# Reworked prologue start (first loads, first weight split, gate matmul order) and row-sum-of-squares reduction moved to split fp32r operands

A Trainium2 kernel in Tile, reviewed for correctness before it was run.

## The reference

~~~python
import jax, jax.numpy as jnp
from jax import lax
import numpy as np
D_MODEL = 1024
BATCH = 1
SEQ = 512
DEPTH = 1
A_HEADS = 8
A_HEAD_DIM = 64
A_WIDTH = A_HEADS * A_HEAD_DIM
MOBA_BLOCK = 256
MOBA_TOPK = 3
MOBA_QCHUNK = 32
ROPE_THETA = 10000.0
B_HEADS = 4
B_HEAD_DIM = 128
B_WIDTH = B_HEADS * B_HEAD_DIM
MLSTM_CHUNK = 64
CONV_WIDTH = 4
D_FF = ((8 * D_MODEL + 3 * 256 - 1) // (3 * 256)) * 256
NORM_EPS = 1e-6
IN_SIZES = [A_WIDTH, A_WIDTH, A_WIDTH,
            2 * B_WIDTH,
            B_WIDTH, B_WIDTH,
            B_HEADS, B_HEADS,
            D_MODEL, D_MODEL]
IN_WIDTH = sum(IN_SIZES)
IN_SPLITS = [int(s) for s in np.cumsum(IN_SIZES)[:-1]]
kernel_name = "moba_mlstm_gated_hybrid"
def rms_norm(x, g):
    xf = x.astype(jnp.float32)
    y = xf * lax.rsqrt(jnp.mean(xf * xf, axis=-1, keepdims=True) + NORM_EPS)
    return (y * g.astype(jnp.float32)).astype(x.dtype)
def rope(x, pos):
    half = x.shape[-1] // 2
    inv = ROPE_THETA ** (-jnp.arange(half, dtype=jnp.float32) / half)
    ang = pos.astype(jnp.float32)[:, None] * inv[None, :]
    cos, sin = jnp.cos(ang), jnp.sin(ang)
    xf = x.astype(jnp.float32)
    x1, x2 = xf[..., :half], xf[..., half:]
    return jnp.concatenate([x1 * cos - x2 * sin, x2 * cos + x1 * sin], axis=-1).astype(x.dtype)
def causal_depthwise_conv(x, w):
    width, chans = w.shape
    return lax.conv_general_dilated(
        x, w[:, None, :].astype(x.dtype), window_strides=(1,),
        padding=((width - 1, 0),), dimension_numbers=('NWC', 'WIO', 'NWC'),
        feature_group_count=chans)
def moba_attention(q, k, v):
    bn, nh, s, dh = q.shape
    nb = -(-s // MOBA_BLOCK)
    sp = nb * MOBA_BLOCK
    pad = ((0, 0), (0, 0), (0, sp - s), (0, 0))
    q, k, v = jnp.pad(q, pad), jnp.pad(k, pad), jnp.pad(v, pad)
    kb = k.reshape(bn, nh, nb, MOBA_BLOCK, dh)
    vb = v.reshape(bn, nh, nb, MOBA_BLOCK, dh)
    scale = dh ** -0.5
    topk = min(MOBA_TOPK, nb - 1)
    nq = sp // MOBA_QCHUNK
    qc = jnp.moveaxis(q.reshape(bn, nh, nq, MOBA_QCHUNK, dh), 2, 0)
    starts = jnp.arange(nq) * MOBA_QCHUNK
    if topk > 0:
        kmean = kb.astype(jnp.float32).mean(axis=3)
        gate = jnp.einsum('bhsd,bhnd->bhsn', q.astype(jnp.float32), kmean)
        q_blk = jnp.arange(sp) // MOBA_BLOCK
        past = jnp.arange(nb)[None, :] < q_blk[:, None]
        gate = jnp.where(past, gate, -jnp.inf)
        top_val, top_idx = lax.top_k(gate, topk)
        valid = jnp.isfinite(top_val)
        idx_c = jnp.moveaxis(top_idx.reshape(bn, nh, nq, MOBA_QCHUNK, topk), 2, 0)
        val_c = jnp.moveaxis(valid.reshape(bn, nh, nq, MOBA_QCHUNK, topk), 2, 0)
        xs = (qc, starts, idx_c, val_c)
    else:
        xs = (qc, starts)
    bi = jnp.arange(bn)[:, None, None, None]
    hi = jnp.arange(nh)[None, :, None, None]
    def attend_chunk(args):
        qi, start = args[0], args[1]
        blk = start // MOBA_BLOCK
        k_own = lax.dynamic_index_in_dim(kb, blk, axis=2, keepdims=False)
        v_own = lax.dynamic_index_in_dim(vb, blk, axis=2, keepdims=False)
        qpos = start + jnp.arange(MOBA_QCHUNK)
        kpos = blk * MOBA_BLOCK + jnp.arange(MOBA_BLOCK)
        causal = kpos[None, :] <= qpos[:, None]
        s_own = jnp.einsum('bhqd,bhkd->bhqk', qi, k_own).astype(jnp.float32) * scale
        s_own = jnp.where(causal, s_own, -jnp.inf)
        if topk > 0:
            idx_i, valid_i = args[2], args[3]
            k_sel = kb[bi, hi, idx_i]
            v_sel = vb[bi, hi, idx_i]
            s_sel = jnp.einsum('bhqd,bhqrkd->bhqrk', qi, k_sel).astype(jnp.float32) * scale
            s_sel = jnp.where(valid_i[..., None], s_sel, -jnp.inf)
            s_sel = s_sel.reshape(bn, nh, MOBA_QCHUNK, topk * MOBA_BLOCK)
            p = jax.nn.softmax(jnp.concatenate([s_sel, s_own], axis=-1), axis=-1).astype(v.dtype)
            p_sel = p[..., :topk * MOBA_BLOCK].reshape(bn, nh, MOBA_QCHUNK, topk, MOBA_BLOCK)
            return (jnp.einsum('bhqrk,bhqrkd->bhqd', p_sel, v_sel)
                    + jnp.einsum('bhqk,bhkd->bhqd', p[..., topk * MOBA_BLOCK:], v_own))
        p = jax.nn.softmax(s_own, axis=-1).astype(v.dtype)
        return jnp.einsum('bhqk,bhkd->bhqd', p, v_own)
    out = lax.map(attend_chunk, xs)
    return jnp.moveaxis(out, 0, 2).reshape(bn, nh, sp, dh)[:, :, :s]
def mlstm_chunkwise(q, k, v, i_pre, f_pre):
    bn, nh, s, d = q.shape
    L = MLSTM_CHUNK
    nc = s // L
    f32 = jnp.float32
    q = q.astype(f32)
    k = k.astype(f32) * (d ** -0.5)
    v = v.astype(f32)
    log_f = jax.nn.log_sigmoid(f_pre.astype(f32))
    log_i = i_pre.astype(f32)
    def chunks(a):
        return jnp.moveaxis(a.reshape(bn, nh, nc, L, *a.shape[3:]), 2, 0)
    tri = jnp.tril(jnp.ones((L, L), dtype=bool))
    def step(carry, xs):
        C, n, m = carry
        qc, kc, vc, ic, fc = xs
        b = jnp.cumsum(fc, axis=-1)
        dmat = jnp.where(tri, b[..., :, None] - b[..., None, :] + ic[..., None, :], -jnp.inf)
        m_inter = b + m[..., None]
        m_t = jnp.maximum(m_inter, dmat.max(axis=-1))
        sc = jnp.einsum('bhtd,bhsd->bhts', qc, kc) * jnp.exp(dmat - m_t[..., None])
        w_inter = jnp.exp(m_inter - m_t)
        num = (jnp.einsum('bhts,bhse->bhte', sc, vc)
               + w_inter[..., None] * jnp.einsum('bhtd,bhde->bhte', qc, C))
        den = sc.sum(axis=-1) + w_inter * jnp.einsum('bhtd,bhd->bht', qc, n)
        h = num / jnp.maximum(jnp.abs(den), jnp.exp(-m_t))[..., None]
        b_tot = b[..., -1]
        g = b_tot[..., None] - b + ic
        m_new = jnp.maximum(b_tot + m, g.max(axis=-1))
        w_c = jnp.exp(b_tot + m - m_new)
        w_s = jnp.exp(g - m_new[..., None])
        C = w_c[..., None, None] * C + jnp.einsum('bhs,bhsd,bhse->bhde', w_s, kc, vc)
        n = w_c[..., None] * n + jnp.einsum('bhs,bhsd->bhd', w_s, kc)
        return (C, n, m_new), h
    init = (jnp.zeros((bn, nh, d, d), f32), jnp.zeros((bn, nh, d), f32), jnp.zeros((bn, nh), f32))
    _, hs = lax.scan(step, init, (chunks(q), chunks(k), chunks(v), chunks(log_i), chunks(log_f)))
    return jnp.moveaxis(hs, 0, 2).reshape(bn, nh, s, d)
def setup_inputs(seed: int = 0) -> dict:
    key = jax.random.key(seed)
    ks = jax.random.split(key, 16)
    nrm = jax.random.normal
    f32 = jnp.float32
    return {
        "x": nrm(ks[0], (BATCH, SEQ, D_MODEL), f32),
        "norm_mix_g": 1.0 + 0.02 * nrm(ks[1], (DEPTH, D_MODEL), f32),
        "w_in": nrm(ks[2], (DEPTH, D_MODEL, IN_WIDTH), f32) * D_MODEL ** -0.5,
        "conv_w": nrm(ks[3], (DEPTH, CONV_WIDTH, 2 * B_WIDTH), f32) * CONV_WIDTH ** -0.5,
        "b_igate": 0.1 * nrm(ks[4], (DEPTH, B_HEADS), f32),
        "b_fgate": jnp.linspace(3.0, 6.0, B_HEADS, dtype=f32)[None, :] + 0.1 * nrm(ks[5], (DEPTH, B_HEADS), f32),
        "mlstm_norm_g": 1.0 + 0.02 * nrm(ks[6], (DEPTH, B_WIDTH), f32),
        "w_proj_a": nrm(ks[7], (DEPTH, A_WIDTH, D_MODEL), f32) * A_WIDTH ** -0.5,
        "w_proj_b": nrm(ks[8], (DEPTH, B_WIDTH, D_MODEL), f32) * B_WIDTH ** -0.5,
        "w_out": nrm(ks[9], (DEPTH, D_MODEL, D_MODEL), f32) * D_MODEL ** -0.5,
        "norm_ffn_g": 1.0 + 0.02 * nrm(ks[10], (DEPTH, D_MODEL), f32),
        "w_gate_up": nrm(ks[11], (DEPTH, D_MODEL, 2 * D_FF), f32) * D_MODEL ** -0.5,
        "w_down": nrm(ks[12], (DEPTH, D_FF, D_MODEL), f32) * D_FF ** -0.5,
        "norm_final_g": 1.0 + 0.02 * nrm(ks[13], (D_MODEL,), f32),
    }
def reference(x, norm_mix_g, w_in, conv_w, b_igate, b_fgate, mlstm_norm_g, w_proj_a, w_proj_b,
              w_out, norm_ffn_g, w_gate_up, w_down, norm_final_g):
    bn, s, _ = x.shape
    pos = jnp.arange(s)
    def to_heads(t, nh):
        return t.reshape(bn, s, nh, -1).transpose(0, 2, 1, 3)
    h = x
    for l in range(DEPTH):
        u = rms_norm(h, norm_mix_g[l])
        z = u @ w_in[l]
        qa, ka, va, qk_b, vb, ob, ib, fb, ga, gb = jnp.split(z, IN_SPLITS, axis=-1)
        qa = rope(to_heads(qa, A_HEADS), pos)
        ka = rope(to_heads(ka, A_HEADS), pos)
        ya = moba_attention(qa, ka, to_heads(va, A_HEADS))
        ya = ya.transpose(0, 2, 1, 3).reshape(bn, s, A_WIDTH)
        qk_b = jax.nn.silu(causal_depthwise_conv(qk_b, conv_w[l]))
        qb, kb_ = jnp.split(qk_b, 2, axis=-1)
        i_pre = (ib + b_igate[l].astype(ib.dtype)).transpose(0, 2, 1)
        f_pre = (fb + b_fgate[l].astype(fb.dtype)).transpose(0, 2, 1)
        hb = mlstm_chunkwise(to_heads(qb, B_HEADS), to_heads(kb_, B_HEADS), to_heads(vb, B_HEADS),
                             i_pre, f_pre)
        hb = hb * lax.rsqrt(jnp.mean(hb * hb, axis=-1, keepdims=True) + NORM_EPS)
        hb = hb.transpose(0, 2, 1, 3).reshape(bn, s, B_WIDTH) * mlstm_norm_g[l].astype(jnp.float32)
        yb = (jax.nn.sigmoid(ob.astype(jnp.float32)) * hb).astype(u.dtype)
        merged = (jax.nn.sigmoid(ga) * (ya @ w_proj_a[l])
                  + jax.nn.sigmoid(gb) * (yb @ w_proj_b[l]))
        h = h + merged @ w_out[l]
        u = rms_norm(h, norm_ffn_g[l])
        g, up = jnp.split(u @ w_gate_up[l], 2, axis=-1)
        h = h + (jax.nn.silu(g) * up) @ w_down[l]
    return rms_norm(h, norm_final_g)
_drawn_inputs = setup_inputs
def setup_inputs(seed=0):
    import zlib
    import numpy as np
    out = dict(_drawn_inputs(seed))
    spreads = {}
    factors = {'norm_mix_g': 4.548,
     'b_igate': 64.0,
     'mlstm_norm_g': 21.373,
     'norm_ffn_g': 4.1,
     'norm_final_g': 7.515}
    for name, (base, spread) in spreads.items():
        noise = np.random.default_rng([zlib.crc32(name.encode()), seed]).standard_normal(out[name].shape)
        drawn = base * np.exp(spread * noise) if base else spread * noise
        out[name] = __import__('jax').numpy.asarray(drawn.astype(out[name].dtype))
    for name, factor in factors.items():
        out[name] = (out[name] * factor).astype(out[name].dtype)
    return out
~~~

## The kernel before

This version passed the check below.

Parts that the change does not touch are left out, as marked.

~~~python
from contextlib import ExitStack
import numpy as np
import concourse.bass as bass
import concourse.tile as tile
from concourse import mybir
from concourse._compat import with_exitstack
F32 = mybir.dt.float32
F32R = mybir.dt.float32r
BF16 = mybir.dt.bfloat16
AF = mybir.ActivationFunctionType
ALU = mybir.AluOpType
AX = mybir.AxisListType.X
P = 128
S = 512
D = 1024
KT = D // P
AH = 8
BH = 4
DFF = 2816
FT = DFF // P
EPS = 1e-6
NEG = -1e30
NEGM = -3e38
SETS = {AF.Exp: 6, AF.Ln: 6, AF.Silu: 18, AF.Sigmoid: 2}
QA, KA, VA, QKB, VB, OB, IB, FB, GA, GB = 0, 512, 1024, 1536, 2560, 3072, 3584, 3588, 3592, 4616
G1, G2, G3, CV, MG, GBIAS = 0, 8, 16, 24, 56, 60
NV = 61
NWARM = 9
C_ID, C_TRI, C_HM, C_MM = 0, 128, 256, 260
NC_ = C_MM + 128
RS = [slice(0, 512), slice(512, 896), slice(896, 1280), slice(1280, 1792)]
RW = 1792
KR = [(0, slice(0, 512)), (1, slice(0, 384)), (2, slice(0, 256)), (2, slice(256, 384))]
WO = (0, 4, 1, 5, 2, 6, 3, 7)
# ... lines 35 to 48 left out
UNITS = _unit_order()
NGEN = len(UNITS)
NG = 5
DS_AFTER = {4: 0, 8: 1, 12: 2, 16: 3, 21: 4}
H_OFF, L_OFF, S_OFF, U_OFF, E_OFF, O_OFF, D_OFF, S4_OFF, R_OFF, RD_OFF = 1800, 800, 3800, 0, 3000, 1500, 1500, 10000, 1440, 1360
PRE = 120
ITEMS = []
# ... lines 56 to 60 left out
def hybrid_layer_kernel(ctx: ExitStack, tc, xT, wall, wgu, wds, wdl, g3v, vecs, wgates, consts, rope, out):
    nc = tc.nc
    V, A, T = nc.vector, nc.scalar, nc.tensor
    NA, NA4, NR, NR1, NW = 34, 7, 7, 3, 10
    NX = 2
    cst = ctx.enter_context(tc.tile_pool(name="cst", bufs=1))
    act = ctx.enter_context(tc.tile_pool(name="act", bufs=NA))
    sm = ctx.enter_context(tc.tile_pool(name="sm", bufs=6))
    psum = ctx.enter_context(tc.tile_pool(name="ps", bufs=2, space=bass.MemoryType.PSUM))
    dram = ctx.enter_context(tc.tile_pool(name="dr", bufs=1, space=bass.MemoryType.DRAM))
# ... lines 71 to 74 left out
    def slot(dt=F32, name="a"):
        return act.tile([P, S], dt, name=nm(name), tag="A")
    def slot4(dt=F32, name="f"):
        return act.tile([P, 4, S], dt, name=nm(name), tag="A4", bufs=NA4)
    def blk(dt=F32, name="b", raw=False):
        t = dict(tag="R", bufs=NR) if raw else dict(tag="W", bufs=NW)
        return act.tile([P, 2 * S], dt, name=nm(name), **t)
    def blk2(dt=F32, name="b", raw=False):
        return blk(dt, name, raw).rearrange("p (x c) -> p x c", x=2)
    def mmb():
        return psum.tile([P, S], F32, name=nm("mm"), tag="mm", bufs=3)
    def sb():
        return psum.tile([P, S], F32, name=nm("s"), tag="S", bufs=3)
    def accb():
        return psum.tile([P, S], F32, name=nm("acc"), tag="acc", bufs=2)
    def small(shape, name="sm", dt=F32):
        return sm.tile(shape, dt, name=nm(name), tag="sm%d" % shape[-1])
    f = lambda t: t.bitcast(F32)
    ph = {"set": None, "load": None, "ins": [], "manual": True}
    raw_ins = lambda i: getattr(i, "ins", i)
    def table(set_id):
        if ph["set"] == set_id:
# ... lines 97 to 104 left out
    def act_(out_, in_, func, **kw):
# ... lines 106 to 113 left out
        return i
    def split_hl(src, name="h", dst=None):
        h, l = dst or (slot(F32R, name + "h"), slot(F32R, name + "l"))
        act_(h, src, AF.Copy)
        V.tensor_tensor(l, src, f(h), op=ALU.subtract)
        return h, l
    quads = {}
    def pair4(key, i):
        if i % 2 == 0:
            quads[key] = slot4(F32R, key)
        o = 2 * (i % 2)
        return quads[key][:, o, :], quads[key][:, o + 1, :]
    raw = {}
    whl = {}
    wstate = {"pair": 0, "split": 0}
    NU = len(UNITS)
    LOOK = 2
    def load_pair():
        p = wstate["pair"]
        if p * 2 >= NU:
            return
        for u in (2 * p, 2 * p + 1):
            raw[u] = blk(name="raw", raw=True)
            nc.sync.dma_start(raw[u], wall[u])
        wstate["pair"] += 1
    def split_unit():
        u = wstate["split"]
        wstate["split"] += 1
        whl[u] = split_hl(raw.pop(u), dst=(blk(F32R, "wh"), blk(F32R, "wl")))
        if u % 2 == 1:
            load_pair() if u < NGEN - 4 else st["load"]()
    def mm3(ps, wh, wl, wk, rh, rl, start, stop):
        n = len(wk)
        for j, k in enumerate(wk):
            c = slice(k * P, (k + 1) * P)
            T.matmul(ps, wh[:, c], rh[j], start=start and j == 0, stop=False)
            T.matmul(ps, wl[:, c], rh[j], start=False, stop=False)
            T.matmul(ps, wh[:, c], rl[j], start=False, stop=stop and j == n - 1)
    man = ExitStack()
    man.enter_context(tc.manual_schedule())
    warm = cst.tile([P, 1], F32, name="warm")
    V.memset(warm, 1.0)
    table(SETS[AF.Exp])
    act_(warm, warm, AF.Copy)
    zero = cst.tile([P, S], BF16, name="zero")
    V.memset(zero, 0.0)
    wps = sb()
    for _ in range(NWARM):
        T.matmul(wps, zero[:, 0:P], zero, start=True, stop=True)
    vec = cst.tile([P, NV], F32, name="vec")
    nc.scalar.dma_start(vec, vecs)
    t0 = [slot4(name="raw0") for _ in range(2)]
    xs = [slot(name="x") for _ in range(KT)]
    for k in range(KT):
        for j in (0, 2) if k == 0 else (0,):
            c = slice(j * P, (j + 2) * P if k == 0 else S)
            nc.sync.dma_start(t0[k // 4][:, k % 4, c], wall[k // 2, :, (k % 2) * S : (k % 2 + 1) * S][:, c])
            if j == 0:
                nc.sync.dma_start(xs[k], xT[k])
    wstate["pair"] = 2
    wstate["split"] = 4
    load_pair()
    con = cst.tile([P, NC_], F32, name="con")
    nc.sync.dma_start(con, consts)
    gw = slot(name="gw").rearrange("p (k c) -> p k c", c=64)
    nc.sync.dma_start(gw, wgates)
    cosr, sinr = slot(name="cos"), slot(name="sin")
    nc.sync.dma_start(cosr, rope[0])
    nc.sync.dma_start(sinr, rope[1])
    col = lambda i: vec[:, i : i + 1]
    ident = con[:, C_ID : C_ID + P]
    ones = cst.tile([P, P], F32, name="ones")
    V.memset(ones, 1.0)
    epsc = cst.tile([P, 1], F32, name="epsc")
    V.memset(epsc, EPS)
    onesr = cst.tile([P, P], F32R, name="onesr")
    V.tensor_copy(onesr, ones)
    pos = [0]
    zqk = {}
    uh, ul = [], []
    ssum = {}
    def add_sq(key, src, k):
        if k == 0:
            ssum[key] = slot(name="sq")
            act_(ssum[key], src, AF.Square)
            return
        s = slot(name="sq")
        act_(s, src, AF.Square)
        V.tensor_tensor(ssum[key], ssum[key], s, op=ALU.add)
    gws = []
    def split_gw():
        for j in range(2):
            t = slot(F32R, "gws").rearrange("p (k x c) -> p k x c", k=4, x=2)
            split_hl(gw[:, 4 * j : 4 * j + 4, :], dst=(t[:, :, 0, :], t[:, :, 1, :]))
            gws.extend(t[:, k] for k in range(4))
    w0h, w0l = ([slot4(F32R, "w0") for _ in range(2)] for _ in range(2))
    ps0 = [mmb(), mmb(), accb(), accb()]
    for k in range(KT):
        if k < 4:
            t = blk2(F32R, "u", raw=k < 2)
            h, l = t[:, 0, :], t[:, 1, :]
        else:
            h, l = slot(F32R, "uh"), slot(F32R, "ul")
        wh, wl = w0h[k // 4][:, k % 4], w0l[k // 4][:, k % 4]
        halves = [(0, 1), (2, 3)] if k == 0 else [range(4)]
        c = slice(0, P * len(halves[0]))
        split_hl(t0[k // 4][:, k % 4, c], dst=(wh[:, c], wl[:, c]))
        act_(h, xs[k], AF.Copy, scale=col(G1 + k))
        V.scalar_tensor_tensor(l, xs[k], col(G1 + k), f(h), op0=ALU.mult, op1=ALU.subtract)
        uh.append(h)
        ul.append(l)
        for js in halves:
            if js[0]:
                c = slice(2 * P, S)
                split_hl(t0[0][:, 0, c], dst=(wh[:, c], wl[:, c]))
            for n, (w, r) in enumerate(((wh, h), (wl, h), (wh, l))):
                for j in js:
                    T.matmul(ps0[j], w[:, j * P : (j + 1) * P], r, start=k == 0 and n == 0, stop=k == KT - 1 and n == 2)
        if k:
            add_sq(1, xs[k - 1], k - 1)
        if k == KT - 4:
            load_pair()
        if k >= KT - 3:
            split_unit()
        if k == KT - 2:
            split_gw()
    add_sq(1, xs[KT - 1], KT - 1)
    for i in range(4):
        z = zqk["qk"[i // 2], i % 2] = slot(name="z")
        act_(z, ps0[i], AF.Copy)
    pos[0] = 4
    mask2 = cst.tile([P, 2 * P], F32, name="mask2")
    V.memset(mask2[:, 0:P], 0.0)
    V.tensor_copy(mask2[:, P:], con[:, C_TRI : C_TRI + P])
    mmask = con[:, C_MM : C_MM + P]
    def newton(r, v, new):
        t = new()
        V.tensor_tensor(t, r, r, op=ALU.mult)
        V.scalar_tensor_tensor(t, t, -0.5, v, op0=ALU.mult, op1=ALU.mult)
        V.scalar_tensor_tensor(t, t, 1.5, r, op0=ALU.add, op1=ALU.mult)
        return t
    def columns(row, dst, n=1):
        d = dram.tile([n, S], F32, name=nm("row"))
        nc.gpsimd.dma_start(d, row)
        for h in range(n):
            nc.gpsimd.dma_start(dst[:, :, h], d[h].rearrange("(j p) -> p j", p=P))
    def rstd_rows(ssq, c=slice(0, S)):
        n = c.stop - c.start
        ps = sb()
        for j, q in enumerate(ssq):
            T.matmul(ps[:, :n], ones, q[:, c], start=j == 0, stop=j == len(ssq) - 1)
        v, r = slot(name="v")[:, :n], slot(name="r")[:, :n]
        act_(r, ps[:, :n], AF.Ln, scale=1.0 / D, bias=epsc)
        V.tensor_scalar(v, ps[:, :n], 1.0 / D, EPS, op0=ALU.mult, op1=ALU.add)
        act_(r, r, AF.Exp, scale=-0.5)
        return newton(r, v, lambda: slot(name="rn")[:, :n])
    bulk = []
    def advance(n=1):
        for _ in range(n):
            while bulk:
                try:
                    next(bulk[0])
                    break
                except StopIteration:
                    bulk.pop(0)
    def drain(g=None):
        while bulk and (g is None or g in bulk):
            advance()
    def add(g):
        bulk.append(g)
        return g
    def fill(n=1, mid=None):
        for _ in range(n):
            u = pos[0]
            if u >= len(UNITS):
                if mid:
                    mid()
                return
            while wstate["split"] <= min(u + LOOK, NGEN - 1):
                split_unit()
            pos[0] += 1
            kind, i = UNITS[u]
            g = run[kind](i, *whl.pop(u))
            next(g, None)
            if mid:
                mid()
            for _ in g:
                pass
    run = {}
    ctxd = {}
    def proj(wh, wl):
        ps = mmb()
        mm3(ps, wh, wl, range(8), uh, ul, True, True)
        return ps
    st = {}
    def run_qk(kind):
        def fn(i, wh, wl):
            ps = proj(wh, wl)
            yield
            z = slot(name="z")
# ... lines 314 to 321 left out
    def rope_group(kind, g):
# ... lines 323 to 326 left out
        V.tensor_tensor(t, z2, sinr, op=ALU.mult)
        V.tensor_tensor(r1, r1, t, op=ALU.subtract)
        yield
        V.tensor_tensor(r2, z2, cosr, op=ALU.mult)
# ... lines 331 to 333 left out
        sd = dram.tile([4, P, S], F32, name=nm("sd"))
        h1, l1 = split_hl(r1, "r1")
        h2, l2 = split_hl(r2, "r2")
        for e, t in enumerate((h1, h2, l1, l2)):
            nc.sync.dma_start(sd[e], f(t))
        lay = [("qs", (0, 1, 2, 3))] if kind == "q" else [("ks1", (0, 1, 0, 1)), ("ks2", (2, 3, 2, 3))]
        for key, parts in lay:
            stk = slot4(F32R, key)
            for e, i in enumerate(parts):
                (nc.gpsimd if e % 2 else nc.sync).dma_start(
                    f(stk[32 * e : 32 * e + 32]), sd[i].rearrange("(h r) t -> r h t", h=4)
                )
# ... lines 346 to 358 left out
    def gate_group(g):
        r1, r2 = zqk.pop(("rq", g))
        bd = kmbd.pop(g)
        ps = sb()
        for t in range(2):
            o = ps[:, 4 * t : 4 * t + 4]
            c = slice(256 + t * P, 256 + (t + 1) * P)
            T.matmul(o, r1[:, c], bd[:, 0, :], start=True, stop=False)
            T.matmul(o, r2[:, c], bd[:, 1, :], start=False, stop=True)
        vb = cst.tile([P, 2, 4], F32, name=nm("vb"))
# ... lines 369 to 374 left out
    def run_v(kind):
        def products(ps, t, units):
            c = slice(t * P, (t + 1) * P)
            for j, (wh, wl) in units:
                for e in range(2):
                    k = 2 * j + e
                    h, l = wh[:, S * e : S * e + S], wl[:, S * e : S * e + S]
                    T.matmul(ps, uh[k][:, c], h, start=k == 0, stop=False)
                    T.matmul(ps, uh[k][:, c], l, start=False, stop=False)
                    T.matmul(ps, ul[k][:, c], h, start=False, stop=k == KT - 1)
        def evacuate(ps, t):
            c = slice(t * P, (t + 1) * P)
            for j in range(2):
                d = st[kind, j]
                o = ps[:, 256 * j : 256 * j + 256]
                if kind == "va":
                    o = o.rearrange("p (h d) -> p h d", h=4)
                    h, l = d[:, :, t * P : t * P + 64], d[:, :, t * P + 64 : (t + 1) * P]
                else:
                    o = o.rearrange("p (h d) -> p h d", h=2)
                    h, l = d[:, 0:4:2, c], d[:, 1:4:2, c]
                act_(h, o, AF.Copy, scale=rt[:, t : t + 1])
                V.scalar_tensor_tensor(l, o, rt[:, t : t + 1], f(h), op0=ALU.mult, op1=ALU.subtract)
        def fn(i, wh, wl):
            if i == 0:
                st[kind] = []
                st[kind, "ps"] = [mmb(), mmb()]
                for j in range(2):
                    d = st[kind, j] = slot4(F32R, kind)
# ... lines 404 to 425 left out
    qkm = {}
    def run_qkb(i, wh, wl):
        ps = proj(wh, wl)
        yield
# ... lines 430 to 455 left out
    def run_g(kind):
        def fn(i, wh, wl):
            ps = proj(wh, wl)
            yield
# ... lines 460 to 468 left out
    mgd = []
    def run_p(m, wh, wl):
        if m >= 6:
            load_xr()
# ... lines 473 to 485 left out
    h1d = dram.tile([4, P, D], F32, name="h1d")
    ng2 = cst.tile([P, KT], F32, name="ng2")
    def load_xr():
        m = WO[len(xr)]
        t = act.tile([P, S], F32, name=nm("xr"), tag="X", bufs=NX)
# ... lines 491 to 494 left out
    HS = S // 2
# ... lines 496 to 508 left out
    def residual():
        while trq:
# ... lines 511 to 518 left out
            )
    def run_wo(i, wh, wl):
        if len(xr) < KT:
            load_xr()
# ... lines 523 to 532 left out
        if m < 4:
# ... lines 534 to 537 left out
            act_(hh, u, AF.Copy, scale=-1.0)
            V.scalar_tensor_tensor(ll, u, -1.0, f(hh), op0=ALU.mult, op1=ALU.subtract)
        else:
            k = m - 4
# ... lines 542 to 544 left out
            V.tensor_scalar(v[:, HS:S], b, ng, None, op0=ALU.mult)
            split_hl(v, dst=bpair(1, k))
            w = slot(name="v2")
            V.tensor_tensor(w[:, 0:HS], u[:, HS:S], v[:, HS:S], op=ALU.subtract)
            V.tensor_tensor(w[:, HS:S], u[:, 0:HS], w[:, 0:HS], op=ALU.subtract)
            split_hl(w, dst=bpair(2, k))
            V.tensor_tensor(u[:, 0:HS], v[:, 0:HS], w[:, 0:HS], op=ALU.subtract)
            if k == 0:
                bq[(3, 0)] = slot4(F32R, "bq")
            split_hl(u[:, 0:HS], dst=bop(6, k))
        add_sq(2, h, WO.index(m))
    run["wo"] = run_wo
# ... lines 557 to 559 left out
    def gu_load(i):
        w11 = act.tile([P, S], F32, name=nm("w11"), tag="R1", bufs=NR1)
        nc.sync.dma_start(w11, wgu[i][:, 1024:1536])
        s13 = blk2(name="s13", raw=True)
        nc.sync.dma_start(s13, wgu[i][:, None, 0:512].to_broadcast([P, 2, 512]))
        nc.gpsimd.dma_start(s13, wgu[i][:, 512:1536].rearrange("p (x c) -> p x c", x=2), accum_op=ALU.add)
        r = blk2(name="raw", raw=True)
        nc.sync.dma_start(r, wgu[i].rearrange("p (x c) -> p x c", x=4)[:, 1:4:2])
        sw["gu", i] = {"w11": w11, "r": r, "s13": s13}
    clock = {"at": {}, "end": 0}
    def plan():
        t = 0
        LONG = {"W12": 4, "LAST": 1, "W22": 4, "S4": 5}
        seq = [(ITEMS[0], "W11")]
        for j, x in enumerate(ITEMS):
            if j == len(ITEMS) - 1:
                seq += [(x, w) for w in ("S1", "S2", "W12", "S3", "LAST", "W22", "S4")]
                continue
# ... lines 578 to 586 left out
    def gu_prep(i):
        key = ("gu", i)
        g = sw[key]
        r, s13, w11 = g["r"], g["s13"], g["w11"]
        def hl(w, src, dst):
            at(key, w, -H_OFF)
            act_(dst[0], src, AF.Copy)
            at(key, w, -L_OFF)
            V.tensor_tensor(dst[1], src, f(dst[0]), op=ALU.subtract)
            return dst
        g["W11"] = hl("W11", w11, (slot(F32R, "w11h"), slot(F32R, "w11l")))
        h, l = hl("S1", s13, wpair())
        g["S1"], g["S3"] = (h[:, 0, :], l[:, 0, :]), (h[:, 1, :], l[:, 1, :])
        at(key, "S2", -S_OFF)
        V.tensor_tensor(s13[:, 0, :], s13[:, 0, :], w11, op=ALU.add)
        V.tensor_tensor(s13[:, 1, :], s13[:, 0, :], r[:, 1], op=ALU.add)
        h, l = hl("S2", s13, wpair())
        g["S2"], g["S4"] = (h[:, 0, :], l[:, 0, :]), (h[:, 1, :], l[:, 1, :])
        h, l = hl("W12", r, wpair())
        g["W22"], g["W12"] = (h[:, 0, :], l[:, 0, :]), (h[:, 1, :], l[:, 1, :])
    def ds_load(n):
        g = sw["ds", n] = {"w": {}}
        for j, k in enumerate(("W11", "W21", "W22", "W12")):
            g[k] = blk(name="raw", raw=True)
            nc.sync.dma_start(g[k], wds[n, j])
        if n == NG - 1:
            for k in range(LK):
                raw["dl", k] = blk(name="raw", raw=True)
                nc.sync.dma_start(raw["dl", k], wdl[k])
    DS_W = ("W11", "S1", "S2", "W12", "S3", "S4", "W22")
    def ds_prep(n):
# ... lines 618 to 620 left out
        for k in DS_W if n < NG - 1 else DS_W[:3] + (0, 1) + DS_W[3:5] + DS_W[:4:-1]:
# ... lines 622 to 632 left out
            at(key, k, -L_OFF)
            V.tensor_tensor(w[k][1], g[k], f(w[k][0]), op=ALU.subtract)
    def prod(ps, w, o, first=False):
        wh, wl = w
        for k in range(4):
            c = slice(k * P, (k + 1) * P)
            bh, bl = bop(o, k)
            T.matmul(ps, wh[:, c], bh, start=first and k == 0, stop=False, skip_group_check=not first)
            T.matmul(ps, wl[:, c], bh, start=False, stop=False, skip_group_check=not first)
            T.matmul(ps, wh[:, c], bl, start=False, stop=k == 3, skip_group_check=not first)
    A_, B_ = slice(0, HS), slice(HS, S)
    def gu_first(i):
        key = ("gu", i)
        g = sw[key]
        at(key, "W11")
        g["X"] = mmb()[:, 0:HS]
        prod(g["X"], g["W11"], 0, first=True)
        at(key, "W11", R_OFF)
        g["s"] = slot(name="s12")
        act_(g["s"][:, A_], g["X"], AF.Copy)
    def gu_main(i):
        key = ("gu", i)
        g = sw[key]
        x, s12 = g["X"], g["s"]
        at(key, "S2")
        prod(x, g["S2"], 4)
        at(key, "S2", R_OFF)
        act_(s12[:, B_], x, AF.Copy)
        at(key, "S1")
        z = g["Z"] = sb()[:, 0:HS]
        prod(z, g["S1"], 1, first=True)
        at(key, "S1", R_OFF)
        gt = g["t"] = slot(name="gt")
        act_(gt[:, B_], z, AF.Copy)
        at(key, "W12")
        y = accb()[:, 0:HS]
        prod(y, g["W12"], 2, first=True)
        if i == 0:
            residual()
            rb2 = st["rb2"] = rstd_rows([ssum[2]])
            rc, nrc = st["rc"], st["nrc"] = [cst.tile([P, 4], F32, name=n_) for n_ in ("rc2", "nrc2")]
            columns(rb2[0:1, :], rc.rearrange("p (j h) -> p j h", h=1))
            V.tensor_scalar(nrc, rc, -1.0, None, op0=ALU.mult)
        at(key, "W22", U_OFF)
        u = g["u"] = slot(name="up")
        V.tensor_tensor(u[:, A_], y, s12[:, A_], op=ALU.subtract)
        at(key, "S3")
        prod(x, g["S3"], 5)
        at(key, "S3", R_OFF)
        V.tensor_tensor(gt[:, B_], x, gt[:, B_], op=ALU.add)
    hb = [[] for _ in range(NG)]
    hid = []
    def gu_last(i):
        key = ("gu", i)
        g = sw.pop(key)
        x, z, t, u, s12 = g["X"], g["Z"], g["t"], g["u"], g["s"]
        rb2 = st["rb2"]
        at(key, "S4")
        prod(z, g["S4"], 3)
        at(key, "W22", E_OFF)
        V.scalar_tensor_tensor(u[:, B_], z, -1.0, s12[:, B_], op0=ALU.mult, op1=ALU.subtract)
        V.tensor_tensor(t[:, B_], t[:, B_], rb2[:, B_], op=ALU.mult)
        at(key, "W22")
        prod(x, g["W22"], 6)
        at(key, "W22", E_OFF + 1500)
        V.tensor_tensor(t[:, A_], x, rb2[:, A_], op=ALU.mult)
        act_(t, t, AF.Silu)
        if i >= 4 * NG:
            V.tensor_tensor(u[:, A_], u[:, A_], t[:, A_], op=ALU.mult)
            V.scalar_tensor_tensor(u[:, B_], u[:, B_], -1.0, t[:, B_], op0=ALU.mult, op1=ALU.mult)
            h, l = slot(F32R, "ach"), slot(F32R, "acl")
            c = act_(h, u, AF.Copy)
            V.tensor_tensor(l, u, f(h), op=ALU.subtract)
            hid.append((h, l))
            if i == FT - 1:
                ph["ins"].append(raw_ins(c))
        elif i % 2 == 0:
# ... lines 710 to 712 left out
            V.tensor_tensor(u[:, B_], t[:, B_], u[:, A_], op=ALU.add)
            st["even"] = (u, t, split_hl(u, "ac"))
        else:
            at(key, "W22", O_OFF)
            e, b12, p0 = st.pop("even")
            V.scalar_tensor_tensor(u[:, B_], u[:, B_], -1.0, t[:, B_], op0=ALU.mult, op1=ALU.mult)
            V.tensor_tensor(u[:, A_], u[:, A_], t[:, A_], op=ALU.mult)
            p1 = split_hl(u, "ac")
            V.tensor_tensor(b12[:, B_], b12[:, B_], u[:, B_], op=ALU.add)
            V.scalar_tensor_tensor(b12[:, A_], u[:, B_], -1.0, e[:, B_], op0=ALU.mult, op1=ALU.subtract)
            p2 = split_hl(b12, "ac")
            V.tensor_tensor(e[:, A_], u[:, A_], b12[:, A_], op=ALU.subtract)
            q = slot(F32R, "ac")
            split_hl(e[:, A_], dst=(q[:, A_], q[:, B_]))
            ops = [(p[0][:, c], p[1][:, c]) for p in (p0, p1, p2) for c in (A_, B_)]
            hb[i // 4].append(ops + [(q[:, A_], q[:, B_])])
    def ds_prod(ps, w, n, o, t, first=False):
        wh, wl = w
        c = slice(t * P, (t + 1) * P)
        for k in range(2):
            bh, bl = (x[:, c] for x in hb[n][k][o])
            d = slice(k * S, (k + 1) * S)
            T.matmul(ps, bh, wh[:, d], start=first and k == 0, stop=False, skip_group_check=not first)
            T.matmul(ps, bh, wl[:, d], start=False, stop=False, skip_group_check=not first)
            T.matmul(ps, bl, wh[:, d], start=False, stop=k == 1, skip_group_check=not first)
    LK = FT - 4 * NG
    DL = []
    def dl_prep(k):
        at(ITEMS[-1], "W12", -H_OFF)
        DL.append(split_hl(raw.pop(("dl", k)), dst=(blk(F32R, "w"), blk(F32R, "w"))))
    def ds_run(n):
        key = ("ds", n)
        w = sw.pop(key)["w"]
        r, nr = ([st[x][:, t : t + 1] for t in range(4)] for x in ("rc", "nrc"))
        Lo, Hi = slice(0, S), slice(S, D)
        to = lambda t, c, s: nc.gpsimd.dma_start(h1d[t][:, c], s, accum_op=ALU.add)
        two = range(2)
        X = [mmb() for t in two]
        s1, s2, x3 = [], [], []
        for t in two:
# ... lines 753 to 755 left out
            s1.append(slot(name="s1"))
            act_(s1[t], X[t], AF.Copy, scale=r[t])
        Z = [sb() for t in two]
        for t in two:
# ... lines 760 to 762 left out
            x3.append(slot(name="x3"))
            act_(x3[t], Z[t], AF.Copy, scale=r[t + 2])
        for t in two:
            at(key, "S2", 1360 * t)
            ds_prod(X[t], w["S2"], n, 4, t)
            at(key, "S2", 1360 * t + RD_OFF)
            s2.append(slot(name="s2"))
            act_(s2[t], X[t], AF.Copy, scale=r[t + 2])
        for t in two:
            at(key, "W12", 1360 * t)
            y = accb()
            ds_prod(y, w["W12"], n, 2, t, first=True)
            at(key, "W12", 1360 * t + D_OFF)
            V.scalar_tensor_tensor(s1[t], y, r[t], s1[t], op0=ALU.mult, op1=ALU.subtract)
            to(t, Lo, s1[t])
        for t in two:
# ... lines 779 to 783 left out
        for t in two:
            at(key, "S4", 1360 * t)
            ds_prod(Z[t], w["S4"], n, 3, t)
            at(key, "S4", 1360 * t + D_OFF)
            V.scalar_tensor_tensor(s2[t], Z[t], nr[t + 2], s2[t], op0=ALU.mult, op1=ALU.subtract)
            to(t + 2, Lo, s2[t])
        for t in two:
# ... lines 791 to 793 left out
            o = slot(name="c21")
            act_(o, X[t], AF.Copy, scale=r[t])
            to(t, Hi, o)
        hb[n] = None
    def ds_end():
        n = NG - 1
        key = ("ds", n)
        w = sw.pop(key)["w"]
        r, nr = ([st[x][:, t : t + 1] for t in range(4)] for x in ("rc", "nrc"))
        two = range(2)
        g3, hs = st["h"]
        ss = {}
        U = 1360
        v_ = lambda: small([P, 1], "v1")
        def add_(t, j, ps, c, d=slice(0, S)):
            h = hs[t][j][:, d]
            return V.scalar_tensor_tensor(h, ps[:, d], c, h, op0=ALU.mult, op1=ALU.add)
        def square(t, j, d=slice(0, S)):
            s = v_()
            act_(slot(name="sq")[:, d], hs[t][j][:, d], AF.Square, scale=D**-0.5, accum_out=s)
# ... lines 814 to 828 left out
        def times_g(t, j):
            V.tensor_tensor(hs[t][j], hs[t][j], g3[j], op=ALU.mult)
        def last(ps, t, j, first=False, d=slice(0, S)):
            q, c = slice(t * P, (t + 1) * P), slice(j * S + d.start, j * S + d.stop)
            for k in range(LK):
# ... lines 834 to 839 left out
        X, Z = [mmb() for t in two], [sb() for t in two]
# ... lines 841 to 875 left out
        for t in two:
# ... lines 877 to 884 left out
            q, v, _ = rstd(t, "W22", 2 * U * (t + 1) + 2000)
            qs.append(newton(q, v, v_))
            if t == 0:
                apply(0, qs[0], 1)
# ... lines 889 to 896 left out
        q, v, i = rstd(2, "S4", 2 * U + 1000)
        qs.append(newton(q, v, v_))
        at(key, "S4", 2 * U + 800)
        with tc.issue_after(raw_ins(i[1])):
            apply(1, qs[1], 1)
        y = accb()
        lo, hi = slice(0, HS), slice(HS, S)
        at(key, "S4", 2 * U)
        last(y, 3, 1, first=True, d=lo)
# ... lines 906 to 922 left out
        with tc.issue_after(raw_ins(i[0])):
            times_g(3, 0)
        apply(3, newton(q, v, v_), 1)
    def end_load():
        g3 = [act.tile([P, S], F32, name=nm("g3"), tag="X", bufs=NX) for _ in range(2)]
        hs = [[slot(name="h1") for _ in range(2)] for _ in range(4)]
        for j in range(2):
            nc.sync.dma_start(g3[j], g3v[j * S : (j + 1) * S].partition_broadcast(P))
        for t in range(4):
            for j in range(2):
                nc.sync.dma_start(hs[t][j], h1d[t][:, j * S : (j + 1) * S])
        st["h"] = g3, hs
    def ffn():
        plan()
# ... lines 937 to 940 left out
        def load_next():
            if lpos[0] < len(todo):
                kind, n = todo[lpos[0]]
                if lpos[0] >= 3:
                    tc.cur_priority = clock["base"] + clock["at"].get((todo[lpos[0] - 3], "W11"), clock["end"])
                loads[kind](n)
                lpos[0] += 1
        def prep_next():
            if ppos[0] < len(todo):
                kind, n = todo[ppos[0]]
                prep[kind](n)
                ppos[0] += 1
                load_next()
        st["load"] = load_next
        while pos[0] < NGEN - 1:
            fill(1)
        c = tc.cur_priority
        clock["base"] = c + 60
        prep_next()
        tc.cur_priority = c
        fill(1)
        gu_first(0)
        prep_next()
        for t, (kind, n) in enumerate(ITEMS):
            prep_next()
            if t == len(ITEMS) - 1:
                ds_end()
            elif kind == "ds":
                ds_run(n)
                gu_first(ITEMS[t + 1][1])
            else:
                gu_main(n)
                if n == FT - 2:
                    end_load()
                if ITEMS[t + 1][0] == "gu":
                    gu_first(ITEMS[t + 1][1])
                gu_last(n)
    rb = rstd_rows([ssum[1]])
    V.tensor_tensor(cosr, cosr, rb, op=ALU.mult)
    V.tensor_tensor(sinr, sinr, rb, op=ALU.mult)
    pg = sb()
    for k in range(KT):
        w = gws[k].rearrange("p x c -> p (x c)")
        T.matmul(pg, w, uh[k], start=k == 0, stop=False)
        T.matmul(pg, w, ul[k], start=False, stop=k == KT - 1)
    rt = cst.tile([P, 4], F32, name="rt")
    columns(rb[0:1, :], rt.rearrange("p (j h) -> p j h", h=1))
    man.close()
    ph["manual"] = False
    add(rope_group("q", 0))
    advance(2)
    gt = slot(name="gt")
    act_(gt[0:36, :], pg[64:100, :], AF.Copy)
    V.tensor_tensor(gt[0:36, :], pg[0:36, :], gt[0:36, :], op=ALU.add)
    V.tensor_tensor(gt[0:36, :], gt[0:36, :], rb[0:36, :], op=ALU.mult)
    V.tensor_scalar(gt[0:36, :], gt[0:36, :], vec[0:36, GBIAS : GBIAS + 1], None, op0=ALU.add)
    fill(1)
    advance(1)
    add(rope_group("k", 0))
    advance(2)
    fill(1)
    advance(2)
    fill(1)
    flush()
    scr = dram.tile([BH, RW], F32, name="scr")
    cS = cst.tile([P, 16], F32, name="cS")
    def gates():
        ir, fg = gt[0:4, :], gt[32:36, :]
        ab, lg = slot(name="ab")[32:36, :], slot(name="lg")[32:36, :]
        fr = slot(name="fr")[0:4, :]
        V.scalar_tensor_tensor(ab, fg, -1.0, fg, op0=ALU.mult, op1=ALU.max)
        act_(lg, ab, AF.Exp, scale=-1.0)
        act_(lg, lg, AF.Ln, bias=1.0)
        yield
        V.scalar_tensor_tensor(fr, fg, 0.0, lg, op0=ALU.min, op1=ALU.subtract)
        zr = slot(name="zr")[0:4, :]
        V.memset(zr, 0.0)
        mr = slot(name="mr")[0:4, :]
        V.tensor_tensor_scan(mr, fr, ir, 0.0, op0=ALU.add, op1=ALU.max)
        yield
        rr = [slot(name="rr")[0:4, 0 : c.stop - c.start] for c in RS]
        cr = slot(name="cr")[0:4, :]
        for j in range(4):
            b = slot(name="B")[0:4, :]
            o = j * P
            V.tensor_tensor_scan(b[:, o:], fr[:, o:], zr[:, o:], 0.0, op0=ALU.add, op1=ALU.add)
            V.tensor_tensor(cr[:, o : o + P], ir[:, o : o + P], b[:, o : o + P], op=ALU.subtract)
            V.tensor_tensor(rr[KR[j][0]][:, KR[j][1]], b[:, o:], mr[:, o:], op=ALU.subtract)
            yield
        V.tensor_scalar(mr, mr, -2.0, 78.0, op0=ALU.mult, op1=ALU.min)
# ... lines 1031 to 1043 left out
    def moba_a(h, b):
        qs, k1, k2 = stacks[("qs", h)], stacks[("ks1", h)], stacks[("ks2", h)]
        sums = small([P, 2], "su")
        if b == 0:
            ps = sb()
            cols = (slice(0, P), slice(P, 3 * P))
            for t in range(2):
                o = ps[:, cols[t]]
# ... lines 1052 to 1055 left out
            ms = act.tile([P, S], F32, name=nm("ms"), tag="X", bufs=NX)
# ... lines 1057 to 1062 left out
            for t in range(2):
                act_(pr[:, cols[t]], ms[:, cols[t]], AF.Exp, scale=-1.0, bias=nmx[:, t : t + 1],
                     accum_out=sums[:, t : t + 1])
            def second():
                r = small([P, 2], "rc")
                V.reciprocal(r, sums)
                for t in range(2):
                    act_(pr[:, cols[t]], pr[:, cols[t]], AF.Copy, scale=r[:, t : t + 1])
            return [pr], second
        vb = vbias[h // 4][:, :, h % 4]
        pss, prs = [], []
        ms = act.tile([P, S], F32, name=nm("ms"), tag="X", bufs=NX)
        mx = small([P, 2, 2], "mx")
        for t in range(2):
            ps = sb()
            c = slice(256 + t * P, 256 + (t + 1) * P)
            n = (3 + t) * P
            T.matmul(ps[:, :n], qs[:, c], k1[:, :n], start=True, stop=False)
# ... lines 1081 to 1093 left out
        for t in range(2):
            prs.append(slot(name="P"))
            for blk, src in enumerate(pss[t]):
                c = slice(256 * blk, min(256 * blk + 256, (3 + t) * P))
                act_(prs[t][:, c], src, AF.Exp, scale=0.125, bias=bi[:, blk, t : t + 1],
                     accum_out=s4[:, blk, t : t + 1])
        def second():
# ... lines 1101 to 1103 left out
            for t in range(2):
                c = slice(0, (3 + t) * P)
                act_(prs[t][:, c], prs[t][:, c], AF.Copy, scale=r[:, t : t + 1])
        return prs, second
    def moba_b(h, b, prs):
        res = []
        for half in range(b + 1):
            pt = sb()
            n = 0
            for kk in range(2):
# ... lines 1114 to 1247 left out
    LA, LC = 3, 1
# ... lines 1249 to 1304 left out
def _tiles(w):
    K, M = w.shape
# ... lines 1307 to 1311 left out
def _pack(inp):
# ... lines 1313 to 1362 left out
    rope = np.stack([np.tile(np.cos(ang), (4, 1)), np.tile(np.sin(ang), (4, 1))]).astype(np.float32)
    return {"xT": xT, "wall": wall, "wgu": wgu, "wds": wds, "wdl": wdl, "g3v": np.ascontiguousarray(inp["norm_final_g"]), "vecs": vec, "wgates": wg, "consts": con, "rope": rope}
_INS = ["xT", "wall", "wgu", "wds", "wdl", "g3v", "vecs", "wgates", "consts", "rope"]
def kernel(**inputs):
# ... lines 1367 to 1371 left out
    for name in _INS:
        a = np.ascontiguousarray(packed[name])
        arrays[f"in_{name}_dram"] = a
        args.append(nc.dram_tensor(f"in_{name}_dram", a.shape, mybir.dt.from_np(a.dtype), kind="ExternalInput").ap())
    args.append(nc.dram_tensor("out_0_dram", (4, P, D), F32, kind="ExternalOutput").ap())
# ... lines 1377 to 1382 left out
~~~

## The change

The change shortens the head of the kernel. The first activation tile is fetched on the ACT queue at once while the small `vec` table moves to the SP queue, and the first weight half is split wholly on VectorE so that ScalarE is free for the activation split. The sum-of-squares reduction becomes two fp32r matmuls over a high/low pair instead of one fp32 matmul against `ones`. Six of the eight gate product pairs are issued ahead of the reduction, so TensorE has work while the split is made.

~~~diff
--- before.py
+++ after.py
@@ -150,8 +150,10 @@
             T.matmul(ps, wl[:, c], rh[j], start=False, stop=False)
             T.matmul(ps, wh[:, c], rl[j], start=False, stop=stop and j == n - 1)
     man = ExitStack()
     man.enter_context(tc.manual_schedule())
+    xs = [slot(name="x") for _ in range(KT)]
+    nc.scalar.dma_start(xs[0], xT[0])
     warm = cst.tile([P, 1], F32, name="warm")
     V.memset(warm, 1.0)
     table(SETS[AF.Exp])
     act_(warm, warm, AF.Copy)
@@ -160,17 +162,15 @@
     wps = sb()
     for _ in range(NWARM):
         T.matmul(wps, zero[:, 0:P], zero, start=True, stop=True)
     vec = cst.tile([P, NV], F32, name="vec")
-    nc.scalar.dma_start(vec, vecs)
     t0 = [slot4(name="raw0") for _ in range(2)]
-    xs = [slot(name="x") for _ in range(KT)]
     for k in range(KT):
         for j in (0, 2) if k == 0 else (0,):
             c = slice(j * P, (j + 2) * P if k == 0 else S)
             nc.sync.dma_start(t0[k // 4][:, k % 4, c], wall[k // 2, :, (k % 2) * S : (k % 2 + 1) * S][:, c])
             if j == 0:
-                nc.sync.dma_start(xs[k], xT[k])
+                nc.sync.dma_start(*((xs[k], xT[k]) if k else (vec, vecs)))
     wstate["pair"] = 2
     wstate["split"] = 4
     load_pair()
     con = cst.tile([P, NC_], F32, name="con")
@@ -216,9 +216,13 @@
             h, l = slot(F32R, "uh"), slot(F32R, "ul")
         wh, wl = w0h[k // 4][:, k % 4], w0l[k // 4][:, k % 4]
         halves = [(0, 1), (2, 3)] if k == 0 else [range(4)]
         c = slice(0, P * len(halves[0]))
-        split_hl(t0[k // 4][:, k % 4, c], dst=(wh[:, c], wl[:, c]))
+        if k:
+            split_hl(t0[k // 4][:, k % 4, c], dst=(wh[:, c], wl[:, c]))
+        else:
+            V.tensor_copy(wh[:, c], t0[0][:, 0, c])
+            V.tensor_tensor(wl[:, c], t0[0][:, 0, c], f(wh[:, c]), op=ALU.subtract)
         act_(h, xs[k], AF.Copy, scale=col(G1 + k))
         V.scalar_tensor_tensor(l, xs[k], col(G1 + k), f(h), op0=ALU.mult, op1=ALU.subtract)
         uh.append(h)
         ul.append(l)
@@ -237,8 +241,9 @@
             split_unit()
         if k == KT - 2:
             split_gw()
     add_sq(1, xs[KT - 1], KT - 1)
+    ssum[1] = split_hl(ssum[1], "sq")
     for i in range(4):
         z = zqk["qk"[i // 2], i % 2] = slot(name="z")
         act_(z, ps0[i], AF.Copy)
     pos[0] = 4
@@ -256,18 +261,17 @@
         d = dram.tile([n, S], F32, name=nm("row"))
         nc.gpsimd.dma_start(d, row)
         for h in range(n):
             nc.gpsimd.dma_start(dst[:, :, h], d[h].rearrange("(j p) -> p j", p=P))
-    def rstd_rows(ssq, c=slice(0, S)):
-        n = c.stop - c.start
+    def rstd_rows(hl):
         ps = sb()
-        for j, q in enumerate(ssq):
-            T.matmul(ps[:, :n], ones, q[:, c], start=j == 0, stop=j == len(ssq) - 1)
-        v, r = slot(name="v")[:, :n], slot(name="r")[:, :n]
-        act_(r, ps[:, :n], AF.Ln, scale=1.0 / D, bias=epsc)
-        V.tensor_scalar(v, ps[:, :n], 1.0 / D, EPS, op0=ALU.mult, op1=ALU.add)
+        for j in range(2):
+            T.matmul(ps, onesr, hl[j], start=j == 0, stop=j == 1)
+        v, r = slot(name="v"), slot(name="r")
+        act_(r, ps, AF.Ln, scale=1.0 / D, bias=epsc)
+        V.tensor_scalar(v, ps, 1.0 / D, EPS, op0=ALU.mult, op1=ALU.add)
         act_(r, r, AF.Exp, scale=-0.5)
-        return newton(r, v, lambda: slot(name="rn")[:, :n])
+        return newton(r, v, lambda: slot(name="rn"))
     bulk = []
     def advance(n=1):
         for _ in range(n):
             while bulk:
@@ -668,9 +672,9 @@
         y = accb()[:, 0:HS]
         prod(y, g["W12"], 2, first=True)
         if i == 0:
             residual()
-            rb2 = st["rb2"] = rstd_rows([ssum[2]])
+            rb2 = st["rb2"] = rstd_rows(split_hl(ssum[2], "sq"))
             rc, nrc = st["rc"], st["nrc"] = [cst.tile([P, 4], F32, name=n_) for n_ in ("rc2", "nrc2")]
             columns(rb2[0:1, :], rc.rearrange("p (j h) -> p j h", h=1))
             V.tensor_scalar(nrc, rc, -1.0, None, op0=ALU.mult)
         at(key, "W22", U_OFF)
@@ -974,16 +978,19 @@
                     end_load()
                 if ITEMS[t + 1][0] == "gu":
                     gu_first(ITEMS[t + 1][1])
                 gu_last(n)
-    rb = rstd_rows([ssum[1]])
+    pg = sb()
+    def gate_products(ks):
+        for k in ks:
+            w = gws[k].rearrange("p x c -> p (x c)")
+            T.matmul(pg, w, uh[k], start=k == 0, stop=False)
+            T.matmul(pg, w, ul[k], start=False, stop=k == KT - 1)
+    gate_products(range(6))
+    rb = rstd_rows(ssum[1])
     V.tensor_tensor(cosr, cosr, rb, op=ALU.mult)
     V.tensor_tensor(sinr, sinr, rb, op=ALU.mult)
-    pg = sb()
-    for k in range(KT):
-        w = gws[k].rearrange("p x c -> p (x c)")
-        T.matmul(pg, w, uh[k], start=k == 0, stop=False)
-        T.matmul(pg, w, ul[k], start=False, stop=k == KT - 1)
+    gate_products(range(6, KT))
     rt = cst.tile([P, 4], F32, name="rt")
     columns(rb[0:1, :], rt.rearrange("p (j h) -> p j h", h=1))
     man.close()
     ph["manual"] = False
~~~

## The check

The check is the build for the chip, then a run in the instruction-level simulator with its race detector on. The run must end, and the outputs must be finite and agree with the reference within bounds. The ways it can end:

A. it passes
B. a data race: two accesses to the same memory (SBUF, PSUM or DRAM) that nothing orders, a PSUM bank conflict among them
C. a semaphore race: a wait that different increments can meet, or an increment or clear that is not ordered with a wait and can change what the wait sees
D. deadlock or hang: instructions wait on each other for ever, whether the build finds the cycle, the simulator stops, or the run times out
E. NaN or inf turns up in an output or on the way
F. wrong values: finite, but they differ from the reference by more than the check allows
G. a read of memory that was never written or still holds another tile's data, or an access out of bounds
H. the build refuses the kernel: no space, an operand or instruction that the hardware rules do not allow, or a check of the builder such as low-precision accumulation
I. the chip stops the program with an error

## The review, before the run

**Slots of tag "A" (34), manual part.** The new tiles are the `sqh`/`sql` pair made by `ssum[1] = split_hl(ssum[1], "sq")`.
- In the loop the live set is at most `xs` 8, `gw` 1, cos/sin 2, the running sum and a temporary 2, `uh`/`ul` for k ≥ 4 8, and `gws` 2. That is 23.
- At the new split, every `xs` has had its last read in `add_sq`, and `gw` was consumed by `split_gw`. What remains is cos/sin 2, u 8, gws 2, the sum 1 and the pair 2, then z 4 and `v`, `r`, `rn` 3. That is 22 of 34.
- Moving the `xs` creation up does not change which tile of this tag is written first.

**Slots, FFN part.** `rstd_rows(split_hl(ssum[2], "sq"))` takes two more A slots in `gu_main(0)`.
- No `hb` group exists yet; each later pair holds seven A tiles. The wide B operands appear to sit under "A4" (`slot4(F32R, "bq")`).
- The pair dies after two matmuls. Its first write needs only `ssum[2]`, which the old matmul also needed before `v` and `r` could be written. No new wait cycle appears.

**PSUM.** Tag "S" has three banks. `wps` is finished, `pg` opens in `gate_products(range(6))`, and the reduction takes its own `sb()`.
- `pg` stays open across the reduction, but `start=True` clears written-bits only in its own bank. The Trainium skill's PSUM page gives the zero region as one 2 KiB bank times the written quadrants.
- `start=k == 0` fires once and `stop=k == KT - 1` fires once across the two calls, so the sequence on `pg` is unchanged.
- The read of `pg` into `gt` still follows all 16 matmuls.

**Early loads.** `xs[0]` is written once, on the ACT queue. The conditional `(xs[k], xT[k]) if k else (vec, vecs)` loads `xs[1..7]` and `vec` once each, with `vec` allocated before the loop. For k = 0 the inner loop visits j = 0 and 2, and only j = 0 issues the load. Readers `act_(h, xs[k], ..., scale=col(G1 + k))` and the following `scalar_tensor_tensor` get their waits from Tile.

**First weight split.** For k = 0, `V.tensor_copy(wh[:, c], t0[0][:, 0, c])` writes columns 0..255. The subtraction reads the same columns, and the other half is still split by `split_hl` inside the `js[0]` branch. All 512 columns of `wh` and `wl` are written before their matmuls.

**Least trusted place.** The copy must round to fp32r on VectorE as the ScalarE copy did. If it left full fp32 bits, `wl` would be zero and TensorE would drop the low part for one k of eight. The destination is typed F32R and the kernel already rounds on VectorE into F32R outputs: every `l` tile, and `V.tensor_copy(onesr, ones)`. The residual is computed from the stored `wh`, so a different rounding rule between the two engines would still be compensated.

**Numerics of the reduction.** `onesr` is exact, and high plus low carries nearly the whole fp32 sum. Both products add into fp32 PSUM, first with `start=j == 0`. `v` and `r` read the same `ps`, and the Newton step is unchanged. `onesr` is written before the loop.

**Interface.** `rstd_rows` loses its slice argument. Both visible callers used the default and now pass a pair. It divides by D = 1024, so the per-head mLSTM norm in the omitted lines has no use for it. After the split, `ssum[1]` has no visible reader other than `rstd_rows`.

**Activation tables.** The added ScalarE instructions are `Copy`, which is not in `SETS`, so the Ln/Exp order is kept.

**Race and hang.** There is no hand-written semaphore in the change. Each engine's order in the manual part follows program order, with every producer written ahead of its consumer.

Chances: A 90%, B 1%, C 1%, D 2%, E 1%, F 2%, G 1%, H 2%, I 0%.

Forecast: A.

## The result

The version passed the check. It also gave the right result on a Trainium2 chip.

## Which parts matter

Each of these was run through the same check:

- the change without its part at lines 172 to 220 (from `nc.sync.dma_start(xs[k], xT[k])`) of the kernel before: was refused by the build ("  line 1380, in kernel: with tile.TileContext(nc) as tc:")
- the change without its part at lines 260 to 269 (from `def rstd_rows(ssq, c=slice(0, S)):`) of the kernel before: was refused by the build ("AssertionError: matmul: lhsT has dtype dt.float32 and rhs dt.float32r; when either input is float32 or float32r both must have the same dtype (the compiler back end fails NEFF generation with NCC_IBIR034 "Mixing of 32-bit and non-32-bit Matmult inputs not supported"); tensor_copy one operand into a tile of the other's dtype /   line 1386, in kernel: hybrid_layer_kernel(tc, *args) /   line 990, in hybrid_layer_kernel: rb = rstd_rows(ssum[1])")

## Why

The change holds because each edit that removes something has a partner edit that supplies it. Two runs with a part left out bear on this.

**The reduction's operands.** `T.matmul(ps, onesr, hl[j], start=j == 0, stop=j == 1)` pairs an F32R constant with the F32R pair that `split_hl` makes. With the `rstd_rows` part left out, the matmul still used `ones`, and the build refused it: "lhsT has dtype dt.float32 and rhs dt.float32r". This run settles that `onesr` and the split pair must arrive together. The values hold because the low tile is `src` minus the stored high tile, so two products into one fp32 accumulator restore nearly the whole sum. Passing only the high tile would have dropped the low part; its size against the bounds was not run.

**The swapped loads.** `nc.scalar.dma_start(xs[0], xT[0])` now feeds `xs[0]`, and `(xs[k], xT[k]) if k else (vec, vecs)` gives `vec` its only load, once, at k = 0 and j = 0. The part at lines 172 to 220 contains that load; without it the build stopped at the `TileContext` line. By those line numbers the old `vec` load at line 164 stayed removed, so `vec` would have had no writer and `xs[0]` two. A missing writer of `vec` is the likely reason, but the text printed names only the context line. The same part also held the new k = 0 split, so the run does not separate the two edits.

**The first weight split.** For k = 0, `V.tensor_copy(wh[:, c], t0[0][:, 0, c])` writes columns 0 to 255 and the next line subtracts the stored `f(wh[:, c])`. Columns 256 to 511 still go through `split_hl` in the `js[0]` branch before their matmuls. Subtracting the stored value makes the pair independent of how either engine rounds, provided the stored value is already in the precision that TensorE uses.

**The open gate group.** `pg` now stays open while the reduction runs. `pg = sb()` and `ps = sb()` are two tiles of tag "S", which has `bufs=3`. The Trainium skill's PSUM page says that a first matmul clears written-bits over the bank and quadrants that it writes, so the reduction's `start` cannot reach the bits of `pg`. Within `pg`, `start=k == 0` and `stop=k == KT - 1` each fire once over `range(6)` and `range(6, KT)`. Had both groups shared a bank, the reduction's `start` would have cleared the written-bits of `pg`; not run.

**Slots.** The pair adds two tiles of tag "A". After the prologue split the live set is cos/sin 2, `uh`/`ul` 8, `gws` 2, the sum 1, the pair 2, `z` 4 and `v`, `r`, `rn` 3, which is 22 of 34. In `gu_main(0)` no `hb` group exists yet, and the pair dies after two matmuls. The build finished, so no slot deadlock arose.

**What stays open.** The printed results do not show the numeric margin, which engine limits the prologue, or whether the change saved time.

## On a chip

This version also gave the right result on a Trainium2 chip, so the correctness that a simulator pass leaves open, such as real fp32r rounding in the new VectorE copy, is answered for the run made. Whether the earlier loads and the reordered gate products make the kernel faster is not shown by anything above.

## The review in hindsight

The forecast was right. The step that decided it was pairing each removal with its replacement: "loads `xs[1..7]` and `vec` once each", with the count that only j = 0 issues the load at k = 0. The run without that part was refused by the build, which fits that count, though its printed text does not name the cause.

The PSUM step was also decisive. It noted that `pg` and the reduction hold separate `sb()` tiles and that `start` clears bits only in its own bank, so the split gate group keeps its sums.

One real gap: the review treated `onesr` as a matter of numerics and write order, "`onesr` is exact" and written before the loop, and did not check the operand rule that both matmul inputs must share a dtype when either is float32 or float32r. The code met the rule, since `onesr` is declared F32R and `split_hl` allocates F32R tiles by default, but the run without the `rstd_rows` part shows that this was a place where the build would have refused a mismatch.

The place named for least trust, rounding in `V.tensor_copy` into an F32R tile, was a fair choice. The review met it with the declared tile type and the `l` tiles that VectorE already writes as F32R, and the pass agrees; the earlier `V.tensor_copy(onesr, ones)` says nothing about rounding, since 1.0 is exact.

## What to carry to other kernels

When a change moves one matmul operand to float32r, check that the other operand moved too; the builder refuses float32 against float32r. When loads are swapped between queues, list every tile and count its writers over the loop, because a load removed in one place must reappear exactly once in another. When a group in PSUM is left open across another group's `start=True` matmul, confirm that the two lie in different banks or write different quadrants.
